# A change to a kernel

A Trainium2 kernel in raw Bass. Each change is traced through the code before it is run; then its result is given, and at the end why.

## The inputs

From the reference program:

~~~python
D_MODEL = 2048
BATCH = 1
SEQ = 512
DEPTH = 1
DEC_BATCH = 8
DEC_SEQ = 4
PAST_LEN = 4096
PAGE_SIZE = 128
D_MIX = D_MODEL
D_GLA = D_MIX // 2
GLA_HEADS = 4
GLA_DK = D_GLA // 2 // GLA_HEADS
GLA_DV = D_GLA // GLA_HEADS
GLA_RANK = 16
GLA_TAU = 16.0
GLA_CHUNK = 64
D_CONV = D_MIX // 4
CONV_W = 3
D_CM = D_MIX // 4
CM_HEADS = 4
CM_HD = D_CM // CM_HEADS
CM_CHUNK = 128
D_FF = ((8 * D_MODEL + 3 * 256 - 1) // (3 * 256)) * 256
EPS = 1e-6
IN_SIZES = (GLA_HEADS * GLA_DK, GLA_HEADS * GLA_DK, D_GLA, D_GLA, GLA_RANK,
            D_CONV, D_CONV, D_CONV, D_CM, D_CM)
D_IN = sum(IN_SIZES)
kernel_name = "hybrid_gla_shortconv_chunkmlp_step"
_drawn_inputs = setup_inputs
def setup_inputs(seed: int = 0) -> dict:
    key = jax.random.key(seed)
    ks = jax.random.split(key, 24)
    nrm = lambda k, s: jax.random.normal(k, s, dtype=jnp.float32)
    return {
        "x_prompt": nrm(ks[0], (BATCH, SEQ, D_MODEL)),
        "x_sample": nrm(ks[1], (DEC_BATCH, DEC_SEQ, D_MODEL)),
        "state_gla": nrm(ks[2], (DEPTH, DEC_BATCH, GLA_HEADS, GLA_DK, GLA_DV)),
        "state_conv": nrm(ks[3], (DEPTH, DEC_BATCH, CONV_W - 1, D_CONV)),
        "norm1_g": 1.0 + 0.05 * nrm(ks[4], (DEPTH, D_MODEL)),
        "w_in": nrm(ks[5], (DEPTH, D_MODEL, D_IN)) * D_MODEL ** -0.5,
        "w_a2": nrm(ks[6], (DEPTH, GLA_RANK, GLA_HEADS * GLA_DK)) * GLA_RANK ** -0.5,
        "b_a": 0.1 * nrm(ks[7], (DEPTH, GLA_HEADS * GLA_DK)),
        "gla_g": 1.0 + 0.05 * nrm(ks[8], (DEPTH, D_GLA)),
        "conv_w": nrm(ks[9], (DEPTH, CONV_W, D_CONV)) * CONV_W ** -0.5,
        "conv_b": 0.01 * nrm(ks[10], (DEPTH, D_CONV)),
        "cm_ln_g": 1.0 + 0.05 * nrm(ks[11], (DEPTH, D_CM)),
        "cm_ln_b": 0.01 * nrm(ks[12], (DEPTH, D_CM)),
        "cm_ws": 0.1 * nrm(ks[13], (DEPTH, CM_HEADS, CM_CHUNK, CM_CHUNK)),
        "cm_bs": 1.0 + 0.1 * nrm(ks[14], (DEPTH, CM_HEADS, CM_CHUNK)),
        "w_out": nrm(ks[15], (DEPTH, D_MIX, D_MODEL)) * D_MIX ** -0.5,
        "norm2_g": 1.0 + 0.05 * nrm(ks[16], (DEPTH, D_MODEL)),
        "w_gate": nrm(ks[17], (DEPTH, D_MODEL, D_FF)) * D_MODEL ** -0.5,
        "w_up": nrm(ks[18], (DEPTH, D_MODEL, D_FF)) * D_MODEL ** -0.5,
        "w_down": nrm(ks[19], (DEPTH, D_FF, D_MODEL)) * D_FF ** -0.5,
        "final_g": 1.0 + 0.05 * nrm(ks[20], (D_MODEL,)),
    }
def setup_inputs(seed=0):
    import zlib
    import numpy as np
    out = dict(_drawn_inputs(seed))
    spreads = {}
    factors = {'gla_g': 3.239, 'conv_b': 8.0, 'cm_ln_b': 5.759, 'cm_bs': 3.194, 'norm2_g': 2.826}
    for name, (base, spread) in spreads.items():
        noise = np.random.default_rng([zlib.crc32(name.encode()), seed]).standard_normal(out[name].shape)
        drawn = base * np.exp(spread * noise) if base else spread * noise
        out[name] = __import__('jax').numpy.asarray(drawn.astype(out[name].dtype))
    for name, factor in factors.items():
        out[name] = (out[name] * factor).astype(out[name].dtype)
    return out
~~~

## The kernel

This version passes the check below. Parts that the changes do not touch are left out, as marked.

~~~python
from contextlib import ExitStack
import concourse.bass as bass
from concourse import mybir
F32 = mybir.dt.float32
F32R = mybir.dt.float32r
I32 = mybir.dt.int32
ALU = mybir.AluOpType
ACT = mybir.ActivationFunctionType
P = 128
D = 2048
KT = D // P
TP = 512
DB, DS = 8, 4
TS = DB * DS
T = TP + TS
QB = P + DS
TH = T // 2
HEADS, DK, DV, RANK = 4, 128, 256, 16
CHUNK = 64
# ... lines 20 to 24 left out
T_Q, T_K, T_CV, T_CU, T_V, T_CONV, T_R, N_IN = 1, 5, 9, 13, 17, 25, 37, 45
HK = KT // 2
CH = HK * P
# ... lines 28 to 39 stand in the diff
C11, C22, C12, C21 = range(4)
PARTS = ((0, 0), (1, 1), (0, 1), (1, 0))
T_OF = (0, 3, 1, 2)
T_LAST = HK - 1
MIX_ORDER = list(range(HK, KT)) + list(range(HK))
# ... lines 45 to 55 left out
BLOCKS = tuple((a * TH + at, skip, w) for a in range(2)
# ... lines 57 to 61 left out
A_KINDS = ("var1", "z", "b", "mu", "var_cm", "vvt", "p", "s", "on")
V_KINDS = A_KINDS + ("kdt", "zc", "vt", "qs")
def mixer_plan():
# ... lines 65 to 70 left out
    order = [piece for c in sorted(plan) for piece in plan[c]]
    return plan, order
class Count:
    def __init__(self):
        self.n = 0
# ... lines 76 to 82 stand in the diff
            return ctx.enter_context(nc.sbuf_tensor(name, shape, dt))
        def sem(name):
            return ctx.enter_context(nc.semaphore(name))
# ... lines 86 to 93 left out
        w_hi = sb("w_hi", [P, RING, CH], F32R)
        w_lo = sb("w_lo", [P, RING, CH], F32R)
# ... lines 96 to 102 left out
        with ExitStack() as late:
            sg_hi = late.enter_context(nc.sbuf_tensor("sg_hi", [P, 3, HK, TH], F32R))
            sg_lo = late.enter_context(nc.sbuf_tensor("sg_lo", [P, 3, HK, TH], F32R))
            hst = late.enter_context(nc.sbuf_tensor("hst", [P, 4, T], F32))
            w_22 = late.enter_context(nc.sbuf_tensor("w_22", [P, CH], F32))
            w_12 = late.enter_context(nc.sbuf_tensor("w_12", [P, CH], F32))
            w_s = late.enter_context(nc.sbuf_tensor("w_s", [P, CH], F32))
        with ExitStack() as states:
# ... lines 111 to 116 stand in the diff
        vs4 = sb("vs4", [P, HEADS * DV], F32R)
        kd4 = sb("kd4", [P, HEADS * DK], F32R)
        S = sb("S", [P, HEADS, DV])
        with nc.sbuf_tensor("alw", [P, KT, P], F32R) as alw:
# ... lines 121 to 139 left out
        mxf = mix[:].rearrange("p k t -> p (k t)")
# ... lines 141 to 155 left out
        acc = [ctx.enter_context(nc.psum_tensor(f"acc{i}", [P, 2, 512], F32)) for i in range(2)]
        g01 = ctx.enter_context(nc.psum_tensor("g01", [P, 2, 512], F32))
        g23 = ctx.enter_context(nc.psum_tensor("g23", [P, 2, 512], F32))
        g = [g01[:, 0, :], g01[:, 1, :], g23[:, 0, :], g23[:, 1, :]]
        w_11, w_21 = w_raw[:, 0, :], w_raw[:, 1, :]
        pa, pb, pc, pd = acc[1], acc[0], g01, g23
        opf_hi, opf_lo = (o[:].rearrange("p k t -> p (k t)").rearrange("p (f k t) -> p f k t", f=4, k=HK)
                          for o in (op_hi, op_lo))
        xg = trf.rearrange("p (i b t) -> p i b t", i=HK, b=4)
        hid = tmp[:].rearrange("p a t -> p (a t)").rearrange("p (b t) -> p b t", b=4)
# ... lines 166 to 169 left out
        w_t = hsf[:, 4 * TH:4 * TH + CH]
# ... lines 171 to 176 stand in the diff
            return acc[t % 2][:, :, 0:TH]
# ... lines 178 to 183 left out
        w_landed = [sem(f"w_landed{i}") for i in range(RAW)]
        hi_ready = sem("hi_ready")
        lo_ready = sem("lo_ready")
# ... lines 187 to 189 left out
        op_h = sem("op_h")
        op_rdy = sem("op_rdy")
        sq_done = sem("sq_done")
        sq_add = sem("sq_add")
        chunk_done = sem("chunk_done")
        acc_free = sem("acc_free")
        inter = sem("inter")
        post_v = sem("post_v")
# ... lines 198 to 210 left out
        mix_done = sem("mix_done")
        s0_split_h = sem("s0_split_h")
        s0_split = sem("s0_split")
# ... lines 214 to 219 stand in the diff
        std_done = sem("std_done")
        rstd_ok = sem("rstd_ok")
        h_out = sem("h_out")
        h_in = [sem(f"h_in{i}") for i in range(BATCHES)]
# ... lines 224 to 228 left out
        t_rdy = sem("t_rdy")
# ... lines 230 to 256 left out
        stored = sem("stored")
        plan, order = mixer_plan()
        def number(piece):
            return order.index(piece) + 1
        def parts(kinds, piece):
            return sum(p[0] in kinds for p in order[:number(piece)])
        def landed(c, slot):
            return c * 8 - 8 * (slot % RAW)
        def done(n):
# ... lines 266 to 271 stand in the diff
            return PAIRS_H[(s - FT) // BATCHES]
        def block_of(s, idx):
            return (w_11, w_s[:], w_s[:], w_12[:], w_11 if s <= FT else w_t, w_s[:], w_22[:])[idx]
# ... lines 275 to 278 left out
        def _(sp):
            def load(slot, src, c, cols=CH):
                if not isinstance(c, int) or c >= 4:
                    sp.wait_ge(hi_ready, c - 3)
                    sp.wait_ge(lo_ready, c - 3)
                sp.dma_start(w_raw[:, slot % RAW, 0:cols], src).then_inc(w_landed[slot % RAW], 16)
# ... lines 285 to 292 left out
            for i in range(2, 8):
                load_x(i)
                if i in (3, 5):
                    load(4 + i // 4, w_in[2 + i // 4], 4 + i // 4)
            for dst, src in ((idn[:], ident), (triu[:], tri), (mA[:], maskA), (mS[2 * TS:], maskS), (bm[:], bmask),
# ... lines 298 to 303 stand in the diff
                sp.wait_ge(post_v, parts(V_KINDS, ("s", i + 2)))
                sp.dma_start(s0_dram(gla_s, i), S0[:, i % 2, :]).then_inc(s0_out[i % 2], 16)
            def load_s0(i, again=0):
                if again and i >= 2:
                    sp.wait_ge(s0_out[i % 2], 16 * (i // 2))
# ... lines 309 to 314 left out
            for c in range(6, C_OUT):
# ... lines 316 to 325 left out
                if c == S_AT[-1] + 8:
                    sp.wait_ge(post_v, parts(V_KINDS, ("p", PAIRS - 1)))
                    sp.dma_start(gla_p.rearrange("h d e -> d h e"), S[:]).then_inc(stored, 16)
                    sp.wait_ge(inter, number(("s", 9)))
# ... lines 330 to 335 stand in the diff
                elif pairs_of(s) == 4:
                    src = w_d4[4 * (s - FT - 2 * BATCHES) + j]
                else:
                    src = w_d3[4 * (s - FT) + j]
                if s == 0:
                    if j < 2:
                        sp.wait_ge(hi_ready, C_ST - 3 + j)
                        sp.wait_ge(lo_ready, C_ST - 3 + j)
# ... lines 344 to 347 left out
                else:
                    sp.wait_ge(lo_ready, split(NP * (s - 1) + 4 + j))
                sp.dma_start((w_11, w_21, w_22[:], w_12[:])[j][:, 0:columns(s)], src).then_inc(blk_in[j], 16)
            def spill_h(i):
                sp.wait_ge(acc_free, N_IN + 2 * i + 2)
                sp.dma_start(h_dram[:, 2 * i:2 * i + 2, :], hst[:, 2 * (i % 2):2 * (i % 2) + 2, :]).then_inc(h_out, 16)
            def spill_hidden(j):
                sp.wait_ge(hf_rdy, j + 1)
                for d, t in zip(hf_dram, (hf_hi, hf_lo)):
                    sp.dma_start(d.rearrange("f p j t -> p f j t")[:, :, j, :], t[:].bitcast(F32)).then_inc(hf_out, 16)
            def load_form(c, p):
                j, h, e = PAIR_AT[c], PAIRS_H[c], 4 * (c % 2)
                for d, t in zip(hf_dram, (form_hi, form_lo)):
                    sp.dma_start(t[p][:, e:e + h, :].bitcast(F32), d[HID_FORM[p], :, j:j + h, :])\
# ... lines 362 to 377 stand in the diff
            sp.wait_ge(mix_done, 8)
            sp.dma_start(conv_o, cst[:]).then_inc(stored, 16)
            for s in range(1, FT):
# ... lines 381 to 387 stand in the diff
                if s % 2 == 0 and s >= 4:
# ... lines 389 to 391 left out
            sp.wait_ge(hf_out, 32 * PAIRS_H[0])
# ... lines 393 to 458 left out
        def _(act):
            own, took = Count(), Count()
            def chain(ins):
                ins.then_inc(a_own, 1)
                act.wait_ge(a_own, own.up())
# ... lines 464 to 467 left out
            def split_hi(c, slot):
                act.wait_ge(w_landed[slot % RAW], landed(c, slot))
                if not isinstance(c, int) or c >= 6:
                    act.wait_ge(chunk_done, c - 3)
                nc.scalar.copy(w_hi[:, slot % RING, :], w_raw[:, slot % RAW, :]).then_inc(hi_ready, 1)
# ... lines 473 to 560 left out
            def evac(t):
                if T_CV <= t < T_V:
                    j = t - T_CV
                    take()
                    m = mix[:, 12 + j if t < T_CU else 4 + j, :]
                    nc.scalar.activation(m, m, ACT.Gelu).then_inc(gelu_done, 1)
# ... lines 567 to 581 stand in the diff
                if c % 2 and c > 5:
                    evac(c // 2)
# ... lines 584 to 586 left out
                if c == OSQ_AT:
                    act.wait_ge(post_v, parts(V_KINDS, ("s", 9)))
                    act.wait_ge(post_v, parts(V_KINDS, ("p", PAIRS - 1)))
                    out_squares(0)
# ... lines 591 to 599 stand in the diff
                nc.scalar.activation(tmp[:, n % 2, :], src, ACT.Square).then_inc(hsq_done, 1)
# ... lines 601 to 608 stand in the diff
                nc.scalar.copy(sg_hi[:, 1:3, i, :], xg[:, i, 2:4, :]).then_inc(sg_h, 1)
            def last_single_hi(i):
                act.wait_ge(xg_done, KT - 1 + i)
                b = slice(0, 1) if i == 0 else slice(1, 3)
# ... lines 613 to 619 stand in the diff
                return slice(s % 2, s % 2 + 1) if s < FT else slice(0, 2)
            def bank_read(s, piece):
                act.wait_ge(c_read, 4 * s + piece + (1 if s < FT else 5))
            def to_sbuf(out, bank, s, ready):
                nc.scalar.copy(out[:, sides(s)], bank[:, sides(s), 0:TH]).then_inc(ready, 1)
# ... lines 625 to 667 left out
            def finish_part(i):
# ... lines 669 to 674 left out
                act.wait_ge(part_sq, i + 1)
# ... lines 676 to 701 stand in the diff
            form_t_hi(2, 0, HK, 3 * HK + 1)
# ... lines 703 to 746 left out
        def _(pe):
# ... lines 748 to 755 left out
            def chunk(c, slot, t, par, ks, start, stop, rhs_hi=op_hi, rhs_lo=op_lo, ready=None):
                pe.wait_ge(hi_ready, c - 1)
                pe.wait_ge(lo_ready, c - 1)
                if start and not isinstance(t, int) or start and t > 2:
                    pe.wait_ge(acc_free, t - 1)
                for j, k in enumerate(ks):
                    if ready is not None:
                        ready(k)
                    last = products(par, slot, j, k, start and j == 0, stop and j == len(ks) - 1, rhs_hi, rhs_lo)
                last.then_inc(chunk_done, 1)
# ... lines 766 to 801 left out
            def piece(kind, i):
# ... lines 803 to 903 left out
                last.then_inc(inter, 1)
            for c in range(3, C_OUT):
                if c > 3:
                    t, half = c // 2, c % 2
# ... lines 908 to 925 stand in the diff
                pe.wait_ge(lo_ready, c - 1)
                fresh = idx < 2
                for q in sides:
                    out = banks[idx][:, q, 0:TH]
                    at = (q * h if len(sides) > 1 else 0)
                    for j in range(h):
                        if ready is not None:
                            ready(j)
                        w_h = w_hi[:, slot, (at + j) * P:(at + j + 1) * P]
# ... lines 935 to 941 left out
            def quad(c, n, s, first=False, second=False):
                side = (n // NP) % 2
                for idx in range(NP):
# ... lines 945 to 948 left out
                            def ready(j):
                                if j == 0:
                                    pe.wait_ge(sg_rdy, T_LAST)
                                if j == T_LAST:
                                    pe.wait_ge(sg_rdy, T_LAST + 1)
# ... lines 954 to 963 left out
# ... lines 964 to 982 stand in the diff
                        nc.tensor.matmul(pd[:, 0, 0:TH], w_hi[:, C_ST % RING, 0:P], form_hi[0][:, 0, :], start=True,
                                         stop=True, skip_group_check=True)
# ... lines 985 to 1041 left out
        def _(dve):
            own, took = Count(), Count()
            def chain(ins):
                ins.then_inc(v_own, 1)
                dve.wait_ge(v_own, own.up())
            def take():
                dve.wait_ge(a_to_v, took.up())
            def f32(ap):
                return ap.bitcast(F32)
            def split_lo(c, slot):
                dve.wait_ge(hi_ready, c - 1)
                nc.vector.tensor_tensor(w_lo[:, slot % RING, :], w_raw[:, slot % RAW, :],
                                        f32(w_hi[:, slot % RING, :]), ALU.subtract).then_inc(lo_ready, 1)
# ... lines 1055 to 1307 left out
            def evac(t):
# ... lines 1309 to 1324 left out
                elif t < T_R:
# ... lines 1326 to 1333 left out
                    if part == 2:
                        nc.vector.tensor_tensor(mix[:, 8 + i, :], mix[:, 8 + i, :], tmp[:, 0, :], ALU.mult)\
                            .then_inc(mix_done, 1)
                else:
                    i = t - T_R
                    normalised(two(tmp[:, i % 2, :]), acc[t % 2])
                    dve.wait_ge(acc_free, t + 1)
                    dve.nop().then_inc(v_to_a, 1)
# ... lines 1342 to 1358 stand in the diff
                for kind, i in plan.get(c, ()):
                    if kind in V_KINDS:
                        post(kind, i)
                if c == OSQ_AT:
                    out_square_sum(0)
# ... lines 1364 to 1372 stand in the diff
                    dve.wait_ge(h_out, 8 * m - 16)
                nc.vector.tensor_tensor(two(hst[:, m % 4, :]), acc[(N_IN + m) % 2][:, :, 0:TH], two(trunk[:, m, :]),
                                        ALU.add).then_inc(acc_free, 1)
            def add_square(n):
                before = n + 1 if n < KT else n + 2
                dve.wait_ge(hsq_done, n + 1)
                dve.wait_ge(hsq_add, before)
                nc.vector.tensor_tensor(rstd[:], rstd[:], tmp[:, n % 2, :], ALU.add).then_inc(hsq_add, 1)
# ... lines 1381 to 1386 left out
            def forms(i):
                dve.wait_ge(xg_done, 2 * i + 2)
                dve.wait_ge(sg_h, i + 1)
                nc.vector.tensor_tensor(sg_lo[:, 0, i, :], xg[:, i, 0, :], f32(sg_hi[:, 0, i, :]), ALU.subtract)
                nc.vector.tensor_tensor(sg_lo[:, 1:3, i, :], xg[:, i, 2:4, :], f32(sg_hi[:, 1:3, i, :]), ALU.subtract)\
                    .then_inc(sg_rdy, 1)
                dve.wait_ge(sg_rdy, i + 1)
                differences(xg[:, i], t_made, 3 * i)
# ... lines 1395 to 1406 left out
            def form_t_lo(f, at, end, n):
                dve.wait_ge(t_hi, n)
                nc.vector.tensor_tensor(opf_lo[:, f, at:end], xg[:, at:end, T_OF[f], :], f32(opf_hi[:, f, at:end]),
                                        ALU.subtract).then_inc(t_rdy, 1)
# ... lines 1411 to 1510 left out
            def hidden_t_lo(q):
                dve.wait_ge(ht_hi, q // 2 + 1)
                nc.vector.tensor_tensor(hf_lo[:, 3:7, :], hid, f32(hf_hi[:, 3:7, :]), ALU.subtract).then_inc(hf_rdy, 1)
            dve.wait_ge(acc_free, N_IN)
            nc.vector.memset(rstd[:], 0.0).then_inc(hsq_add, 1)
            dve.wait_ge(x_back, 16 * 4)
# ... lines 1517 to 1537 stand in the diff
                    split_lo(c + 4, c + 4)
                else:
                    if c + 4 == C_ST:
                        sum_block(0, 0)
                    block_lo(0, c + 4 - C_ST)
# ... lines 1543 to 1568 stand in the diff
            sum_block(1, 1)
# ... lines 1570 to 1642 left out
            scale(1, pb, range(0, 4, 2))
            diagonal(0, 2)
# ... lines 1645 to 1651 stand in the diff
def kernel(**inputs):
    import numpy as np
# ... lines 1654 to 1658 left out
    def tiles(w):
        k, m = w.shape
        return w.reshape(2, k // P // 2, P, m // P, P).transpose(3, 0, 2, 1, 4).reshape(m // P * 2, P, -1)
    x = np.concatenate([a["x_prompt"].reshape(TP, D), a["x_sample"].reshape(TS, D)])
    w = a["w_in"][0]
    parts, at = [], 0
# ... lines 1665 to 1670 left out
    wo = a["w_out"][0].reshape(KT, P, D)[MIX_ORDER].reshape(D, D)
    def blocks(w):
        k, m = w.shape
        return w.reshape(k // (2 * P), 2, P, m // P, P).transpose(3, 1, 2, 0, 4).reshape(m // P * 2, P, -1)
# ... lines 1675 to 1682 stand in the diff
            (("norm1_g", D), ("norm2_g", D), ("final_g", D), ("gla_g", HEADS * DV), ("conv_w", 512), ("conv_b", 512),
             ("cm_ln_g", 512), ("cm_ln_b", 512)) for j in range(a[n].size // size)]
    ws = a["cm_ws"][0]
    wsbd = np.zeros((TS, 4, TS), ws.dtype)
# ... lines 1687 to 1689 left out
    tri = ((s <= t) & (s // CHUNK == t // CHUNK)) / 16.0
    tri_s = ((s <= t) & (s // DS == t // DS))[:, :TS] / 16.0
    arrays = {
# ... lines 1693 to 1702 stand in the diff
        "wsbd": wsbd,
        "bs": a["cm_bs"][0].reshape(4 * P),
# ... lines 1705 to 1708 left out
        "maskA": np.tile(s % CHUNK <= t[:, :CHUNK], (1, HEADS)).astype(np.int32),
        "maskS": np.tile(((s <= t) & (s // DS == t // DS))[:TS, :TS], (1, HEADS)).astype(np.int32),
# ... lines 1711 to 1725 left out
~~~

## The check

Each version is built for the chip and then run in the instruction-level simulator with its race detector on. The run must end, and the outputs must be finite and agree with the reference within bounds. A version can fail by a data race, a semaphore race, a deadlock, NaN or inf, wrong values, a read of memory that it has not written, or a refusal by the build. The simulator fills memory that was never written with NaN and refuses most reads of bytes that still belong to an earlier tile.

## Change 1, to the kernel above

~~~diff
--- before.py
+++ after.py
@@ -28,12 +28,14 @@
 RING = 4
 RAW = 2
 C_OUT = 2 * N_IN
-C_ST = C_OUT + 2 * KT
 NP = 7
+HP = HK // 2
 PAIRS_H = (3, 3, 4, 4, 4, 4)
 PAIR_AT = tuple(sum(PAIRS_H[:c]) for c in range(len(PAIRS_H)))
 NCH = len(PAIRS_H)
 BATCHES = KT // 4
+C_B = C_OUT + NP * BATCHES
+C_ST = C_B + KT
 NS = FT + NCH * BATCHES
 HID_FORM = (0, 3, 6, 1, 4, 2, 5)
 TAIL = NS - BATCHES
@@ -76,7 +78,7 @@
     def up(self):
         self.n += 1
         return self.n
-def build(nc, xT, w_alr, w_in, w_out, w_gu, w_d4, w_d3, vecs, wa2, wm, wsbd, bs, s0, cbuf, ident, tri, maskA, maskS,
+def build(nc, xT, w_alr, w_in, w_oa, w_out, w_gu, w_d4, w_d3, vecs, wa2, wm, wsbd, bs, s0, cbuf, ident, tri, maskA, maskS,
           bmask, yT, gla_p, gla_s, conv_o, cmv):
     with ExitStack() as ctx:
         def sb(name, shape, dt=F32):
@@ -111,6 +113,10 @@
             s0_hi = states.enter_context(nc.sbuf_tensor("s0_hi", [P, 2, 4 * DV], F32R))
             s0_lo = states.enter_context(nc.sbuf_tensor("s0_lo", [P, 2, 4 * DV], F32R))
             qm = states.enter_context(nc.sbuf_tensor("qm", [P, DB * QB + TS], F32R))
+        with ExitStack() as late:
+            late.enter_context(nc.sbuf_tensor("mix_head", [P, KT, T], F32))
+            fa_hi = late.enter_context(nc.sbuf_tensor("fa_hi", [P, 3, HP, TH], F32R))
+            fa_lo = late.enter_context(nc.sbuf_tensor("fa_lo", [P, 3, HP, TH], F32R))
         mix = sb("mix", [P, KT, T])
         kd = sb("kd", [P, 4, HEADS * DK])
         ov = sb("ov", [3 * TS, HEADS * DV])
@@ -171,6 +177,11 @@
         sq4 = [b.rearrange("p (q t) -> p q t", q=2) for b in (tmp[:, 0, :], tmp[:, 1, :], gate, up)]
         form_hi = (sg_hi[:, 0], opf_hi[:, 0], opf_hi[:, 1], sg_hi[:, 1], opf_hi[:, 2], sg_hi[:, 2], opf_hi[:, 3])
         form_lo = (sg_lo[:, 0], opf_lo[:, 0], opf_lo[:, 1], sg_lo[:, 1], opf_lo[:, 2], sg_lo[:, 2], opf_lo[:, 3])
+        mg = mxf[:, HK * T:].rearrange("p (i b t) -> p i b t", i=HP, b=4)
+        ta_hi, ta_lo = ([o[:, f // 2, HP * (f % 2):HP * (f % 2) + HP] for f in range(4)] for o in (opf_hi, opf_lo))
+        mixform_hi = (fa_hi[:, 0], ta_hi[0], ta_hi[1], fa_hi[:, 1], ta_hi[2], fa_hi[:, 2], ta_hi[3])
+        mixform_lo = (fa_lo[:, 0], ta_lo[0], ta_lo[1], fa_lo[:, 1], ta_lo[2], fa_lo[:, 2], ta_lo[3])
+        aside = hid.rearrange("p (q r) t -> p q r t", q=2)
         h_dram = nc.dram_tensor("h_dram", (P, KT, T), F32).ap()
         hf_dram = [nc.dram_tensor(f"hf_dram{i}", (NP, P, FT // 2, TH), F32).ap() for i in range(2)]
         def accv(t):
@@ -214,6 +225,18 @@
         s0_in = [sem(f"s0_in{i}") for i in range(2)]
         s0_out = [sem(f"s0_out{i}") for i in range(2)]
         x_back = sem("x_back")
+        blk_a_in = [sem(f"blk_a_in{i}") for i in range(4)]
+        fa_h = sem("fa_h")
+        fa_rdy = sem("fa_rdy")
+        ta_made = sem("ta_made")
+        ta_h = sem("ta_h")
+        ta_rdy = sem("ta_rdy")
+        sa_made = sem("sa_made")
+        seeded_a = sem("seeded_a")
+        p5_aside = sem("p5_aside")
+        u1_aside = sem("u1_aside")
+        seeded_da = sem("seeded_da")
+        ca_read = sem("ca_read")
         hsq_done = sem("hsq_done")
         hsq_add = sem("hsq_add")
         var_done = sem("var_done")
@@ -266,6 +289,12 @@
             return C_ST + n + 1
         def split(n):
             return C_ST + n - 1
+        def done_a(n):
+            return C_OUT + n + 1
+        def split_a(n):
+            return C_OUT + n - 1
+        def block_a(idx):
+            return (w_11, w_s[:], w_s[:], w_12[:], w_11, w_s[:], w_22[:])[idx]
         def rows(b):
             return trunk[:, 4 * b:4 * b + 4, :].rearrange("p (q r) (t c) -> p q r t c", r=2, t=2)
         def pairs_of(s):
@@ -298,6 +327,16 @@
                              (wa2s, wa2), (wmm, wm), (wsb[:], wsbd), (bsb, bs.partition_broadcast(P)),
                              (cbs[:], cbuf)):
                 sp.dma_start(dst, src).then_inc(mid_in, 16)
+            def load_mix_block(s, j):
+                if s == 0:
+                    if j < 2:
+                        sp.wait_ge(hi_ready, C_OUT - 3 + j)
+                        sp.wait_ge(lo_ready, C_OUT - 3 + j)
+                elif j % 2:
+                    sp.wait_ge(sa_made, 4 * s - 1 + j // 2)
+                else:
+                    sp.wait_ge(lo_ready, split_a(NP * (s - 1) + 4 + j))
+                sp.dma_start((w_11, w_21, w_22[:], w_12[:])[j], w_oa[4 * s + j]).then_inc(blk_a_in[j], 16)
             def s0_dram(t, i):
                 return t[i // 2, i % 2]
             def store_s0(i):
@@ -330,6 +369,12 @@
                     for i in range(4):
                         sp.dma_start(trunk[:, 4 * i:4 * i + 4, :], xT[:, 4 * i:4 * i + 4, :]).then_inc(x_back, 16)
                 load(c, w_in[c - 2], c)
+                if c == C_OUT - 4:
+                    sp.wait_ge(stored, 16)
+                    for i in range(2):
+                        sp.wait_ge(s0_out[i], 16 * 4)
+                if c in (C_OUT - 3, C_OUT - 2):
+                    load_mix_block(0, c - C_OUT + 5)
             def load_block(s, j):
                 if s < FT:
                     src = w_gu[4 * s + j]
@@ -362,16 +407,19 @@
                         .then_inc(form_in[p], 16)
             def load_h(b):
                 sp.dma_start(trunk[:, 4 * b:4 * b + 4, :], h_dram[:, 4 * b:4 * b + 4, :]).then_inc(h_in[b], 16)
-            sp.wait_ge(stored, 16)
-            for i in range(2):
-                sp.wait_ge(s0_out[i], 16 * 4)
-            for c in range(C_OUT, C_ST):
-                load(c, w_out[c - C_OUT], c)
-                if c >= C_OUT + 10 and (c - C_OUT - 10) % 4 == 0:
-                    spill_h((c - C_OUT - 10) // 4)
+            load_mix_block(0, 0)
+            load_mix_block(0, 1)
+            for s in range(1, BATCHES):
+                for j in (1, 3, 0, 2):
+                    load_mix_block(s, j)
+            for c in range(C_B, C_ST):
+                load(c, w_out[c - C_B], c)
+                if c >= C_B + 7 and (c - C_B - 7) % 2 == 0:
+                    spill_h((c - C_B - 7) // 2)
                 if c in (C_ST - 4, C_ST - 3):
                     load_block(0, c - C_ST + 6)
             load_block(0, 0)
+            spill_h(5)
             load_block(0, 1)
             spill_h(6)
             spill_h(7)
@@ -381,7 +429,7 @@
                 for j in (1, 3, 0, 2):
                     load_block(s, j)
                 if s == 2:
-                    sp.wait_ge(t_rdy, 5)
+                    sp.wait_ge(t_rdy, 9)
                     sp.wait_ge(h_out, 16 * HK)
                     load_h(0)
                     load_h(1)
@@ -567,15 +615,59 @@
                 elif t >= T_R:
                     silu(t - T_R)
             def op_hi_tile(k):
-                act.wait_ge(mix_done, 8 if k < 8 else k + 1)
+                act.wait_ge(mix_done, k + 1)
+                act.wait_ge(chunk_done, C_OUT)
                 nc.scalar.copy(op_hi[:, k, :], mix[:, MIX_ORDER[k], :]).then_inc(op_h, 1)
+            def mix_single_hi():
+                act.wait_ge(mix_done, 8)
+                act.wait_ge(post_v, parts(V_KINDS, order[-1]))
+                act.wait_ge(inter, number(order[-1]))
+                act.wait_ge(stored, 16)
+                for i in range(2):
+                    act.wait_ge(s0_out[i], 16 * 4)
+                nc.scalar.copy(fa_hi[:, 0], mg[:, :, 0, :])
+                nc.scalar.copy(fa_hi[:, 1:3], mg[:, :, 2:4, :].rearrange("p i b t -> p b i t")).then_inc(fa_h, 1)
+            def mix_t_hi(f):
+                act.wait_ge(chunk_done, C_OUT - 1)
+                act.wait_ge(ta_made, 3)
+                nc.scalar.copy(ta_hi[f], mg[:, :, T_OF[f], :]).then_inc(ta_h, 1)
+            def seed_da(s):
+                nc.scalar.copy(pd[:, :, 0:TH], pb[:, :, 0:TH]).then_inc(seeded_da, 1)
+            def mix_block_hi(s, idx):
+                n = NP * s + idx
+                act.wait_ge(chunk_done, done_a(n - 4))
+                if idx == 1 and s >= 1:
+                    act.wait_ge(ca_read, 4 * (s - 1))
+                    seed_da(s - 1)
+                if idx == 4:
+                    act.wait_ge(acc_free, N_IN)
+                    if s:
+                        act.wait_ge(ca_read, 4 * (s - 1) + C22 + 1)
+                    nc.scalar.copy(pb[:, :, 0:TH], pa[:, :, 0:TH]).then_inc(seeded_a, 1)
+                if idx == 5:
+                    if s:
+                        act.wait_ge(ca_read, 4 * (s - 1) + C12 + 1)
+                    else:
+                        act.wait_ge(mix_done, KT)
+                    nc.scalar.copy(aside[:, :, 1, :], pc[:, :, 0:TH]).then_inc(p5_aside, 1)
+                if idx == 6:
+                    nc.scalar.copy(aside[:, :, 0, :], pb[:, :, 0:TH]).then_inc(u1_aside, 1)
+                if idx in (0, 3, 6):
+                    act.wait_ge(blk_a_in[(0, 0, 0, 3, 0, 0, 2)[idx]], 16 * (s + 1))
+                else:
+                    act.wait_ge(sa_made, 4 * s + (0, 1, 2, 0, 3, 4, 0)[idx])
+                nc.scalar.copy(w_hi[:, (C_OUT + n) % RING, :], block_a(idx)).then_inc(hi_ready, 1)
             for c in range(3, C_OUT):
                 act.wait_ge(chunk_done, c + 1)
-                if c == C_OUT - 1:
-                    evac(c // 2)
-                    for k in range(HK, KT):
-                        op_hi_tile(k)
-                    split_hi(c + 4, c + 4)
+                if c >= C_OUT - 4:
+                    if c % 2:
+                        evac(c // 2)
+                    mix_block_hi(0, c + 4 - C_OUT)
+                    if c == C_OUT - 4:
+                        mix_single_hi()
+                    if c == C_OUT - 2:
+                        for f in range(4):
+                            mix_t_hi(f)
                     continue
                 if c == 5:
                     early(qT[:, 1, :], accv(2))
@@ -591,9 +683,6 @@
                 split_hi(c + 4, c + 4)
                 if c + 2 in QS_AT:
                     split_s0_hi(QS_AT.index(c + 2))
-                if c == C_OUT - 2:
-                    for k in range(HK):
-                        op_hi_tile(k)
             def square(src, n):
                 if n >= 2:
                     act.wait_ge(hsq_add, n if n < KT else n + 1)
@@ -601,8 +690,6 @@
             def residual_out(m):
                 act.wait_ge(acc_free, N_IN + m + 1)
                 nc.scalar.mul(trunk[:, m, :], hst[:, m % 4, :], vec[:, V_G2 + m:V_G2 + m + 1]).then_inc(xg_done, 1)
-                if m < KT - 2:
-                    square(hst[:, m % 4, :], m)
             def single_hi(i):
                 act.wait_ge(xg_done, 2 * i + 2)
                 nc.scalar.copy(sg_hi[:, 0, i, :], xg[:, i, 0, :])
@@ -613,7 +700,7 @@
                 t = slice(0, 1) if i == 0 else slice(2, 4)
                 nc.scalar.copy(sg_hi[:, b, T_LAST, :], xg[:, T_LAST, t, :]).then_inc(sg_h, 1)
             def form_t_hi(f, at, end, made):
-                act.wait_ge(chunk_done, C_ST - 1 if f < 2 else C_ST)
+                act.wait_ge(chunk_done, C_B if f < 2 else C_ST)
                 act.wait_ge(t_made, made)
                 nc.scalar.copy(opf_hi[:, f, at:end], xg[:, at:end, T_OF[f], :]).then_inc(t_hi, 1)
             def sides(s):
@@ -676,26 +763,45 @@
                 for q in range(2):
                     m = KT - 4 + 2 * q + r
                     nc.scalar.mul(y[:, q, :], y[:, q, :], vec[:, V_GF + m:V_GF + m + 1]).then_inc(y_scaled, 1)
+            for s in range(BATCHES):
+                for idx in range(NP):
+                    if s or idx >= 4:
+                        mix_block_hi(s, idx)
+                    if s == 1:
+                        op_hi_tile(HK + idx)
+                    if s == 2 and idx == 0:
+                        op_hi_tile(KT - 1)
             load_tables(ACT.Sqrt)
-            for c in range(C_OUT, C_ST):
+            split_hi(C_B, C_B)
+            act.wait_ge(chunk_done, done_a(NP * BATCHES - 3))
+            act.wait_ge(ca_read, 4 * (BATCHES - 1))
+            seed_da(BATCHES - 1)
+            for c in range(C_B + 1, C_B + 4):
+                act.wait_ge(chunk_done, c - 3)
+                split_hi(c, c)
+            for c in range(C_B, C_ST):
                 act.wait_ge(chunk_done, c + 1)
-                i, s = divmod(c - C_OUT, 4)
-                if c == C_ST - 2:
-                    form_t_hi(0, 0, HK, 3 * T_LAST + 1)
-                if s % 2:
-                    residual_out(2 * i + s // 2)
-                if c in (C_ST - 3, C_ST - 1):
-                    last_single_hi(int(c == C_ST - 1))
+                m = c - C_B
+                residual_out(m)
+                if m >= KT - 2:
+                    last_single_hi(m - KT + 2)
                 if c + 4 < C_ST:
                     split_hi(c + 4, c + 4)
                 else:
                     block_hi(0, c + 4 - C_ST)
-                if s == 0 and i:
-                    single_hi(i - 1)
-                if c == C_ST - 3:
-                    square(hst[:, 2, :], KT - 2)
-                if c == C_ST - 2:
-                    form_t_hi(1, 0, T_LAST, 3 * T_LAST)
+                if m < KT - 1:
+                    square(hst[:, m % 4, :], m)
+                if m % 2 and m < KT - 2:
+                    single_hi(m // 2)
+                if m == 10:
+                    form_t_hi(0, 0, 4, 3 * 4)
+                    form_t_hi(1, 0, 4, 3 * 4)
+                if m == 13:
+                    form_t_hi(0, 4, 6, 3 * 6)
+                    form_t_hi(1, 4, 6, 3 * 6)
+                if m == KT - 2:
+                    form_t_hi(1, 6, T_LAST, 3 * T_LAST)
+                    form_t_hi(0, 6, HK, 3 * T_LAST + 1)
             form_t_hi(1, T_LAST, HK, 3 * T_LAST + 3)
             block_hi(0, 4)
             square(hst[:, 3, :], KT - 1)
@@ -908,18 +1014,51 @@
                     chunk(c, c, t, t, range(HK * half, HK * (half + 1)), half == 0, half == 1)
                 for kind, i in plan.get(c, ()):
                     piece(kind, i)
-            def op_ready(base):
-                def ready(k):
-                    if k % 2 == 0:
-                        pe.wait_ge(op_rdy, base + k + 2)
-                return ready
+            banks = (pa, pc, pb, pa, pb, pc, pd)
+            def mix_product(s, idx):
+                n = NP * s + idx
+                slot = (C_OUT + n) % RING
+                pe.wait_ge(hi_ready, C_OUT + n - 1)
+                pe.wait_ge(lo_ready, C_OUT + n - 1)
+                for q in range(2):
+                    out = banks[idx][:, q, 0:TH]
+                    for j in range(HP):
+                        at = (q * HP + j) * P
+                        w_h, w_l = w_hi[:, slot, at:at + P], w_lo[:, slot, at:at + P]
+                        x_h, x_l = mixform_hi[idx][:, j, :], mixform_lo[idx][:, j, :]
+                        for i, (w, x) in enumerate(((w_h, x_h), (w_h, x_l), (w_l, x_h))):
+                            last = nc.tensor.matmul(out, w, x, start=idx < 2 and j == 0 and i == 0,
+                                                    stop=j == HP - 1 and i == 2, skip_group_check=True)
+                last.then_inc(chunk_done, 1)
+            pe.wait_ge(fa_rdy, 1)
+            for s in range(BATCHES):
+                for idx in range(NP):
+                    if idx == 0 and s == 0:
+                        pe.wait_ge(acc_free, N_IN - 1)
+                        pe.wait_ge(hi_ready, C_OUT - 1)
+                        for q in range(2):
+                            nc.tensor.matmul(pd[:, q, 0:TH], w_hi[:, C_OUT % RING, 0:P], mixform_hi[0][:, 0, :],
+                                             start=True, stop=True, skip_group_check=True)
+                    elif idx == 0:
+                        pe.wait_ge(ca_read, 4 * (s - 1) + C11 + 1)
+                    elif idx == 1 and s:
+                        pe.wait_ge(ca_read, 4 * (s - 1) + C12 + 1)
+                    elif idx == 2:
+                        pe.wait_ge(seeded_a, s + 1)
+                    elif idx == 4:
+                        pe.wait_ge(u1_aside, s + 1)
+                    elif idx == 5:
+                        pe.wait_ge(p5_aside, s + 1)
+                    elif idx == 6:
+                        pe.wait_ge(seeded_da, s + 1)
+                    if s == 0 and idx in (1, 2, 4, 6):
+                        pe.wait_ge(ta_rdy, (1, 2, 4, 6).index(idx) + 1)
+                    mix_product(s, idx)
+            pe.wait_ge(op_rdy, KT + HK)
             with pe.Fori(0, KT // 2) as i:
-                for s in range(4):
-                    half = s % 2
-                    chunk(i * 4 + (C_OUT + s), C_OUT + s, i * 2 + (N_IN + s // 2), N_IN + s // 2,
-                          range(HK * half, HK * (half + 1)), half == 0, half == 1,
-                          ready=op_ready(KT) if s < 2 else None)
-            banks = (pa, pc, pb, pa, pb, pc, pd)
+                for s in range(2):
+                    pe.wait_ge(ca_read, 4 * (BATCHES - 1) + (C11, C22)[s] + 1)
+                    chunk(i * 2 + (C_B + s), C_B + s, i * 2 + (N_IN + s), N_IN + s, range(HK, KT), True, True)
             def product(c, n, sides, h, e=0, ready=None):
                 slot, idx = (C_ST + n) % RING, n % NP
                 pe.wait_ge(hi_ready, c - 1)
@@ -964,19 +1103,17 @@
                     if second and idx == 1:
                         pe.wait_ge(std_done, 1)
                     if first and idx == 1:
-                        pe.wait_ge(t_rdy, 1)
+                        pe.wait_ge(t_rdy, 6)
                     if first and idx == 2:
                         def ready(j):
-                            if j == 0:
-                                pe.wait_ge(t_rdy, 2)
                             if j == T_LAST:
-                                pe.wait_ge(t_rdy, 3)
+                                pe.wait_ge(t_rdy, 7)
                     if first and idx in (3, 5):
                         pe.wait_ge(sg_rdy, T_LAST + 2)
                     if first and idx == 4:
-                        pe.wait_ge(t_rdy, 4)
+                        pe.wait_ge(t_rdy, 8)
                     if first and idx == 6:
-                        pe.wait_ge(t_rdy, 5)
+                        pe.wait_ge(t_rdy, 9)
                     if first and idx == 0:
                         pe.wait_ge(hi_ready, C_ST - 1)
                         pe.wait_ge(sg_rdy, 1)
@@ -1342,17 +1479,85 @@
                     dve.wait_ge(silu_r, i + 1)
                     nc.vector.tensor_tensor(mix[:, i, :], mix[:, i, :], tmp[:, i % 2, :], ALU.mult)\
                         .then_inc(mix_done, 1)
+            def mix_block_lo(s, idx):
+                n = NP * s + idx
+                slot = (C_OUT + n) % RING
+                dve.wait_ge(hi_ready, split_a(n))
+                nc.vector.tensor_tensor(w_lo[:, slot, :], block_a(idx), f32(w_hi[:, slot, :]), ALU.subtract)\
+                    .then_inc(lo_ready, 1)
+            def mix_sum(s, i):
+                if i == 0:
+                    dve.wait_ge(blk_a_in[1], 16 * (s + 1))
+                    dve.wait_ge(blk_a_in[2], 16 * (s + 1))
+                    if s:
+                        dve.wait_ge(lo_ready, split_a(NP * s - 2))
+                    out, x, y, op = w_s, w_21, w_22, ALU.add
+                elif i == 1:
+                    dve.wait_ge(lo_ready, split_a(NP * s + 1))
+                    out, x, y, op = w_s, w_s, w_11, ALU.subtract
+                elif i == 2:
+                    out, x, y, op = w_11, w_11, w_21, ALU.subtract
+                else:
+                    dve.wait_ge(blk_a_in[3], 16 * (s + 1))
+                    dve.wait_ge(lo_ready, split_a(NP * s + 2))
+                    out, x, y, op = w_s, w_12, w_s, ALU.subtract
+                nc.vector.tensor_tensor(out[:, :], x[:, :], y[:, :], op).then_inc(sa_made, 1)
+            def mix_forms():
+                dve.wait_ge(fa_h, 1)
+                nc.vector.tensor_tensor(fa_lo[:, 0], mg[:, :, 0, :], f32(fa_hi[:, 0]), ALU.subtract)
+                for b in (1, 2):
+                    last = nc.vector.tensor_tensor(fa_lo[:, b], mg[:, :, b + 1, :], f32(fa_hi[:, b]), ALU.subtract)
+                last.then_inc(fa_rdy, 1)
+                dve.wait_ge(fa_rdy, 1)
+                nc.vector.tensor_tensor(mg[:, :, 0:2, :], mg[:, :, 1::2, :], mg[:, :, 0:2, :], ALU.subtract)\
+                    .then_inc(ta_made, 1)
+                dve.wait_ge(ta_made, 1)
+                nc.vector.tensor_tensor(mg[:, :, 3, :], mg[:, :, 3, :], mg[:, :, 0, :], ALU.subtract).then_inc(ta_made, 1)
+                dve.wait_ge(ta_made, 2)
+                nc.vector.tensor_tensor(mg[:, :, 2, :], mg[:, :, 2, :], mg[:, :, 3, :], ALU.subtract).then_inc(ta_made, 1)
+            def mix_t_lo(f):
+                dve.wait_ge(ta_h, f + 1)
+                nc.vector.tensor_tensor(ta_lo[f], mg[:, :, T_OF[f], :], f32(ta_hi[f]), ALU.subtract).then_inc(ta_rdy, 1)
+            def mix_outputs(s, piece):
+                y = rows(s)
+                dve.wait_ge(chunk_done, done_a(NP * s + (3, 4, 5, 6)[piece]))
+                if piece == C11:
+                    out, bank = y[:, :, 0, 0, :], pa
+                elif piece == C22:
+                    dve.wait_ge(seeded_da, s + 1)
+                    out, bank = y[:, :, 1, 1, :], pb
+                elif piece == C12:
+                    out, bank = y[:, :, 0, 1, :], pc
+                else:
+                    out, bank = y[:, :, 1, 0, :], pd
+                nc.vector.tensor_tensor(out, out, bank[:, :, 0:TH], ALU.add).then_inc(ca_read, 1)
+            def mix_summands(s):
+                y = rows(s)
+                dve.wait_ge(ca_read, 4 * s + C22 + 1)
+                dve.wait_ge(u1_aside, s + 1)
+                dve.wait_ge(p5_aside, s + 1)
+                chain(nc.vector.tensor_tensor(y[:, :, :, 1, :], y[:, :, :, 1, :], aside, ALU.add))
             def op_lo_tile(k):
-                dve.wait_ge(op_h, KT + k + 1)
+                dve.wait_ge(op_h, HK + k + 1)
                 nc.vector.tensor_tensor(op_lo[:, k, :], mix[:, MIX_ORDER[k], :], f32(op_hi[:, k, :]), ALU.subtract)\
                     .then_inc(op_rdy, 1)
             for c in range(3, C_OUT):
                 dve.wait_ge(chunk_done, c + 1)
-                if c == C_OUT - 1:
-                    evac(c // 2)
-                    for k in range(HK, KT):
-                        op_lo_tile(k)
-                    split_lo(c + 4, c + 4)
+                if c >= C_OUT - 4:
+                    if c % 2:
+                        evac(c // 2)
+                    if c == C_OUT - 4:
+                        mix_sum(0, 0)
+                    mix_block_lo(0, c + 4 - C_OUT)
+                    if c == C_OUT - 4:
+                        mix_forms()
+                    if c == C_OUT - 3:
+                        mix_sum(0, 1)
+                        mix_sum(0, 2)
+                    if c == C_OUT - 2:
+                        mix_sum(0, 3)
+                        for f in range(4):
+                            mix_t_lo(f)
                     continue
                 if c % 2 and c > 5:
                     evac(c // 2)
@@ -1364,9 +1569,6 @@
                 split_lo(c + 4, c + 4)
                 if c + 2 in QS_AT:
                     split_s0_lo(QS_AT.index(c + 2))
-                if c == C_OUT - 2:
-                    for k in range(HK):
-                        op_lo_tile(k)
             def residual(m):
                 dve.wait_ge(acc_free, N_IN + m)
                 if m % 2 == 0 and m >= 4:
@@ -1517,21 +1719,51 @@
             dve.wait_ge(stored, 16)
             for i in range(2):
                 dve.wait_ge(s0_out[i], 16 * 4)
-            for c in range(C_OUT, C_ST):
+            for s in range(BATCHES):
+                for idx in range(NP):
+                    if idx == 0 and s:
+                        mix_outputs(s - 1, C11)
+                    if idx == 1 and s:
+                        mix_outputs(s - 1, C12)
+                    if idx == 2 and s:
+                        mix_outputs(s - 1, C21)
+                    if s or idx >= 4:
+                        mix_block_lo(s, idx)
+                    if idx == 0 and s:
+                        mix_outputs(s - 1, C22)
+                        mix_sum(s, 0)
+                        mix_summands(s - 1)
+                    if idx == 1 and s:
+                        mix_sum(s, 1)
+                        mix_sum(s, 2)
+                    if idx == 3 and s:
+                        mix_sum(s, 3)
+                    if s == 1:
+                        op_lo_tile(HK + idx)
+                    if s == 2 and idx == 0:
+                        op_lo_tile(KT - 1)
+            last = BATCHES - 1
+            split_lo(C_B, C_B)
+            mix_outputs(last, C11)
+            split_lo(C_B + 1, C_B + 1)
+            mix_outputs(last, C22)
+            mix_summands(last)
+            split_lo(C_B + 2, C_B + 2)
+            mix_outputs(last, C12)
+            split_lo(C_B + 3, C_B + 3)
+            mix_outputs(last, C21)
+            dve.wait_ge(ca_read, 4 * BATCHES)
+            for c in range(C_B, C_ST):
                 dve.wait_ge(chunk_done, c + 1)
-                i, s = divmod(c - C_OUT, 4)
-                m = 2 * i + s // 2
-                if c == C_ST - 2:
-                    form_t_lo(0, 0, HK, 1)
-                if s % 2:
-                    residual(m)
-                if m == KT - 2 and s % 2:
+                m = c - C_B
+                residual(m)
+                if m == KT - 2:
                     dve.wait_ge(acc_free, N_IN + KT - 1)
                     dve.nop().then_inc(c_read, 1)
-                if c == C_ST - 1:
+                if m == KT - 1:
                     break
-                if c == C_ST - 3:
-                    forms(i - 1)
+                if m == KT - 2:
+                    forms(m // 2 - 1)
                     last_single_lo(0)
                     last_difference(0, 1, 0, 1)
                 if c + 4 < C_ST:
@@ -1543,26 +1775,35 @@
                     if c + 4 == C_ST + 1:
                         sum_block(0, 1)
                         sum_block(0, 2)
-                if s == 1 and i and c < C_ST - 3:
-                    forms(i - 1)
-                if s % 2 == 0 and m:
+                if m:
                     add_square(m - 1)
+                if m % 2 == 0 and 0 < m < KT - 2:
+                    forms(m // 2 - 1)
+                if m == 10:
+                    form_t_lo(0, 0, 4, 1)
+                    form_t_lo(1, 0, 4, 2)
+                if m == 13:
+                    form_t_lo(0, 4, 6, 3)
+                    form_t_lo(1, 4, 6, 4)
+                if m == KT - 2:
+                    form_t_lo(1, 6, T_LAST, 5)
+                    form_t_lo(0, 6, HK, 6)
             dve.wait_ge(acc_free, N_IN + KT)
             dve.nop().then_inc(c_read, 7)
-            form_t_lo(1, 0, T_LAST, 2)
             last_single_lo(1)
             last_difference(1, 3, 1, 2)
             last_difference(3, 3, 0, 3)
             last_difference(2, 2, 3, 4)
-            form_t_lo(1, T_LAST, HK, 3)
+            form_t_lo(1, T_LAST, HK, 7)
             block_lo(0, 3)
             block_lo(0, 4)
             sum_block(0, 3)
-            form_t_lo(2, 0, HK, 4)
+            form_t_lo(2, 0, HK, 8)
             block_lo(0, 5)
+            add_square(KT - 2)
             add_square(KT - 1)
             block_lo(0, 6)
-            form_t_lo(3, 0, HK, 5)
+            form_t_lo(3, 0, HK, 9)
             block_lo(1, 0)
             sum_block(1, 0)
             block_lo(1, 1)
@@ -1645,7 +1886,7 @@
             scale(1, pb, range(4, NV_OUT, 2))
             dve.wait_ge(factor_psum, 3)
             scale(0, pc, range(0, NV_OUT, 2))
-INS = ("xT", "w_alr", "w_in", "w_out", "w_gu", "w_d4", "w_d3", "vecs", "wa2", "wm", "wsbd", "bs", "s0", "cbuf",
+INS = ("xT", "w_alr", "w_in", "w_oa", "w_out", "w_gu", "w_d4", "w_d3", "vecs", "wa2", "wm", "wsbd", "bs", "s0", "cbuf",
        "ident", "tri", "maskA", "maskS", "bmask")
 OUTS = (("yT", (P, KT, T)), ("gla_p", (HEADS, DK, DV)), ("gla_s", (HEADS, 2, P, 4 * DV)),
         ("conv_o", (P, 4, 2 + 2 * DB)), ("cmv", (P, 4, TS)))
@@ -1675,8 +1916,7 @@
     gu = np.stack([a["w_gate"][0].reshape(D, FT, P), a["w_up"][0].reshape(D, FT, P)], axis=2).reshape(D, 2 * DFF)
     wgu = blocks(gu)[np.arange(4 * FT).reshape(FT, 4)[:, [0, 2, 3, 1]].reshape(-1)]
     wd = a["w_down"][0].reshape(FT // 2, 2, P, BATCHES, 2, 2, P)
-    def down_blocks(c):
-        part = wd[PAIR_AT[c]:PAIR_AT[c] + PAIRS_H[c]]
+    def down_blocks(part):
         y = np.stack([part[:, k, :, :, :, r, :] for r, k in ((0, 0), (1, 0), (1, 1), (0, 1))])
         return y.transpose(3, 0, 2, 4, 1, 5).reshape(4 * BATCHES, P, -1)
     cols = [feature_major(a[n].reshape(-1, size))[:, :, j] for n, size in
@@ -1693,10 +1933,11 @@
         "xT": feature_major(x),
         "w_alr": wal.reshape(KT, P, RANK).transpose(1, 0, 2),
         "w_in": win,
-        "w_out": tiles(wo),
+        "w_oa": down_blocks(wo[:D // 2].reshape(HP, 2, P, BATCHES, 2, 2, P)),
+        "w_out": tiles(wo)[1::2],
         "w_gu": wgu,
-        "w_d4": np.concatenate([down_blocks(c) for c in range(2, NCH)]),
-        "w_d3": np.concatenate([down_blocks(c) for c in range(2)]),
+        "w_d4": np.concatenate([down_blocks(wd[PAIR_AT[c]:PAIR_AT[c] + PAIRS_H[c]]) for c in range(2, NCH)]),
+        "w_d3": np.concatenate([down_blocks(wd[PAIR_AT[c]:PAIR_AT[c] + PAIRS_H[c]]) for c in range(2)]),
         "vecs": np.concatenate(cols, axis=1),
         "wa2": np.concatenate([a["w_a2"][0], a["w_a2"][0], a["b_a"][:1]]),
         "wm": ws.transpose(2, 0, 1).reshape(P, 4 * P),
~~~

### Trace

1. The diff, hunk by hunk.
 - Constants: `HP = 4`; `C_B = C_OUT + NP * BATCHES`; `C_ST = C_B + KT`.
 - `build` and `INS` gain `w_oa`. New SBUF `fa_hi`, `fa_lo` sit behind a placeholder the size of `mix`.
 - Views `mg`, `ta_hi/lo`, `mixform_hi/lo`, `aside`.
 - Twelve new semaphore names: `blk_a_in`, `fa_*`, `ta_*`, `sa_made`, `seeded_*`, `*_aside`, `ca_read`.
 - Helpers `done_a`, `split_a`, `block_a`.
 - SP: `load_mix_block`, the waits on `stored`/`s0_out` moved to c = C_OUT-4, a shorter `w_out` loop, spills re-timed.
 - ACT: `mix_single_hi`, `mix_t_hi`, `mix_block_hi`, a new tail, and a residual loop of one chunk per output tile.
 - PE: seven products per batch in pa, pb, pc, pd, then `Fori` with two chunks per trip.
 - DVE: `mix_sum`, `mix_forms`, `mix_outputs`, `mix_summands`, `op_lo_tile`, and re-timed forms.
 - Host: `w_oa` blocks, `w_out` becomes `tiles(wo)[1::2]`.

2. Numbers. N_IN = 45, so C_OUT = 90, C_B = 90 + 28 = 118, C_ST = 134. RING = 4, RAW = 2. Product n of the new phase has chunk number 90+n and ready count `split_a(n)` = 89+n, which continues `hi_ready >= c - 1`. Counts of `hi_ready`, `lo_ready` and `chunk_done` stay contiguous.

3. The forms. `mg` covers mix tiles 8..15, with b = 0..3 the two time halves of an even and an odd tile. `fa_hi` takes b0, b2, b3, after `mix_done` 8 and after the last mixer piece. `mix_forms` waits `fa_h` 1, then makes b0 = b1-b0, b1 = b3-b1, b3 = b3-b0, b2 = b2-b3, with waits between dependent operations. In the first, b1 is read for b0 before b1 is overwritten in stream order. `T_OF` (0, 3, 1, 2) selects them in product order. Values close.

4. Does `fa` land on live bytes? It takes 3*4*272*4 = 13056 bytes per partition, twice, over `kd`, `ov` and the like. `mix_single_hi` waits the last `post_v`, the last `inter`, `stored` 16 and both `s0_out` 64. The exact addresses depend on omitted lines; the printed waits cover the mixer users.

5. First block handoff. SP loads blocks 2 and 3 at c = 87 and 88, then blocks 0 and 1 after `hi_ready`/`lo_ready` 87 and 88, which are the splits of chunks 88 and 89. ACT asks for `blk_a_in[0]` 16 for idx 0; DVE asks for blocks 1 and 2 in `mix_sum(0, 0)`. Sums 1..4 meet idx 1, 2, 4, 5. No cycle is visible here. Whether all mixer pieces finish early enough for the SP wait at c = 86 depends on omitted plan lines.

6. Banks and hand-offs in batch 0. Product 0 goes to pa, `seeded_a` copies pa to pb before product 2, `u1_aside` precedes product 4, and `seeded_da` copies pb to pd after `done_a(4)`. In batch 1, ACT runs `seed_da(0)` before it waits `sa_made` 5, and DVE's C22 output waits `seeded_da` 1 before `mix_sum(1, 0)`. So that apparent cycle opens. `ca_read` counts run C11, C22, C12, C21 as 1, 2, 3, 4, matching the constants. `aside` is rewritten only after `ca_read` 3, which follows `mix_summands`.

7. `op_hi[:, 8..15]` is the second half of the flat operand, opf 2 and 3; `ta_hi` uses opf 0 and 1. Disjoint, so writing tiles during batch 1 does not disturb the products. `form_t_hi` for f < 2 waits `chunk_done` 118, when all products are done.

8. The return to plain chunks: ACT runs `split_hi(C_B, C_B)`. Its first line is `act.wait_ge(w_landed[slot % RAW], landed(c, slot))`, with `return c * 8 - 8 * (slot % RAW)`. Is that count still tied to the loads? For c = 2 it gives 16, for c = 3 it gives 24-8 = 16, for c = 88 it gives 704 = 44*16. The formula counts one load per two chunk numbers, from chunk 2.

9. What increments `w_landed`? `load` does, in `sp.dma_start(w_raw[:, slot % RAW, 0:cols], src).then_inc(w_landed[slot % RAW], 16)`. The new blocks for chunks 90..117 go through `load_mix_block`, which ends in `.then_inc(blk_a_in[j], 16)`. So those 28 chunk numbers add nothing to `w_landed`.

10. By hand: after chunk 89 each `w_landed` stands at 704. `load(118, ...)` lifts slot 0 to 720. `landed(118, 118)` = 944. Even all sixteen loads of 118..133, eight per slot, reach only 704 + 128 = 832. The later loads also need `hi_ready` at c - 3, so they stop early: load 121 needs `hi_ready` 118, while chunk 118's split is the 117th. Old c = 90 needed 720, the very next load, so the passing code leaves no spare 224. `landed` is not in the diff.

11. Consequences: ACT stops at `split_hi(118)`. It never reaches `seed_da(BATCHES - 1)`, so PE waits `seeded_da` 4 at product 27, DVE waits `hi_ready` for chunk 118, and SP waits at `load(121)`. No engine can supply the missing increments.

12. The PE loop beyond. `chunk(i * 2 + (C_B + s), C_B + s, ...)` passes a fixed slot, 118 or 119, i.e. ring slots 2 and 3, while the splits of 120 and 121 write slots 0 and 1. Trip 1 would read slots 2 and 3, unordered against the splits of 122 and 123. That is a data race on its own, but it lies after the stuck wait and is not reached.

13. Ranking: the wait for 944 on a semaphore that can reach at most 832 is met on every schedule, ahead of the ring mismatch. Steps 3 to 7 show no earlier race in the printed lines. The forecast is a hang at the first `split_hi` of the shortened `w_out` phase.

Verdict before the run: it deadlocks (chance of passing: 3 in 100).

### Result

The version failed with a data race.

~~~text
RaceCondition: Single-core race (core 0)
READ(w_12) without proper synchronization with prior op WRITE(w_12) that updates blk_a_in3 to 32, but this READ only waited on blk_a_in3 >= 16. The prior op is SDMA packets on HWDGE queue of SP (qSPDynamicHW) engines 0,1,2,3,4,5,6,7,8,9,10,11,12,13,14,15 (#142 on engine 0).
Prior Instruction I-403 :  SP DMACopy wait:S[sa_made]>=4 out=[dt.float32@w_12_set:[[1024, 128], [1, 1024]]] in=[dt.float32@w_oa_set+917504:[[1024, 128], [1, 1024]]] queue=qSPDynamicHW mode=Copy oob_is_err=True cce_op=AluOpType.bypass single_packet=False ant_dge_precooked=True  update:S[blk_a_in3]+=16
Current Instruction I-1911 : ACT TensorCopy wait:S[blk_a_in3]>=16 out=[dt.float32r@w_hi_set+1024:[[4096, 128], [1, 1024]]] in=[dt.float32@w_12_set:[[1024, 128], [1, 1024]]]  update:S[hi_ready]++1
~~~

## Trying a fix

The prior op is SP's load of block (1, 3) into `w_12`, raising `blk_a_in3` to 32 after `sa_made` 4; the reader is ACT's split of product 3, waiting for 16. In batches 1 to 3, `mix_sum(s, 3)` follows `mix_block_lo(s, 3)`, so count 4s + 4 covers both readers. The change's batch 0 calls `mix_sum(0, 3)` at c = 88, before the splits at 89. A repair can put count 4 after them; moving the sum keeps one rule for every batch. Steps 10 and 12 also hold: `landed(118, 118)` is 944 where `load` gives 720, a surplus of 8 * 28, and a two-chunk trip repeats ring slots 2 and 3. Counts from C_B must drop 224, and a trip must span four chunks.

~~~diff
--- before.py
+++ after.py
@@ -285,5 +285,6 @@
             return sum(p[0] in kinds for p in order[:number(piece)])
         def landed(c, slot):
-            return c * 8 - 8 * (slot % RAW)
+            skipped = C_B - C_OUT if isinstance(c, int) and c >= C_B else 0
+            return (c - skipped) * 8 - 8 * (slot % RAW)
         def done(n):
             return C_ST + n + 1
@@ -1056,8 +1057,9 @@
                     mix_product(s, idx)
             pe.wait_ge(op_rdy, KT + HK)
-            with pe.Fori(0, KT // 2) as i:
-                for s in range(2):
-                    pe.wait_ge(ca_read, 4 * (BATCHES - 1) + (C11, C22)[s] + 1)
-                    chunk(i * 2 + (C_B + s), C_B + s, i * 2 + (N_IN + s), N_IN + s, range(HK, KT), True, True)
+            with pe.Fori(0, KT // 4) as i:
+                for s in range(4):
+                    if s < 2:
+                        pe.wait_ge(ca_read, 4 * (BATCHES - 1) + (C11, C22)[s] + 1)
+                    chunk(i * 4 + (C_B + s), C_B + s, i * 4 + (N_IN + s), N_IN + s % 2, range(HK, KT), True, True)
             def product(c, n, sides, h, e=0, ready=None):
                 slot, idx = (C_ST + n) % RING, n % NP
@@ -1556,7 +1558,8 @@
                         mix_sum(0, 2)
                     if c == C_OUT - 2:
-                        mix_sum(0, 3)
                         for f in range(4):
                             mix_t_lo(f)
+                    if c == C_OUT - 1:
+                        mix_sum(0, 3)
                     continue
                 if c % 2 and c > 5:
~~~

`sa_made` 4 now follows DVE's low split of product 3, which follows ACT's high split, and only product 5 needs that sum, so no cycle arises. Chunks 118 and 119 wait for 720, the next load of each slot. Four trips of four chunks use ring slots 2, 3, 0, 1 and alternate the two banks. The risk is a further fault in the unexecuted tail, in overlaid `hst` and `sg_lo` or the re-timed forms, where some lines are left out. Chance of passing: 72 in 100.

The patched version failed with a semaphore race.

~~~text
SemaphoreRace: DVE (I-17458) waits for semaphore $167 h_out >= 16, which can be met by SP (I-449) (incremented it to 16) and also by SP (I-457) (incremented it to 32): on hardware the wait may pass after either.
~~~

### A second try, on top of the first

The `w_12` race is gone, the wait for 944 no longer blocks, and a fault that they hid shows. In `residual(4)` DVE waits for `h_out` 16, `spill_h(0)`'s count; `spill_h(1)` raises it to 32. `spill_h(1)` waits for `acc_free` N_IN + 4, met by `residual(3)`, before that wait. The old loop spilled every fourth load, so a later load, behind the first spill on each ring, had landed and been split before the next spill. The change spills every second: `spill_h(1)` follows `load(127)`, whose `hi_ready` 124 covers chunk 125, loaded before `spill_h(0)`. Nothing orders the increments. Later pairs repeat this. Each spill must follow its predecessor's full count; a wait in `spill_h` supplies that for all, and keeps the change's placement.

~~~diff
--- before.py
+++ after.py
@@ -397,4 +397,6 @@
             def spill_h(i):
                 sp.wait_ge(acc_free, N_IN + 2 * i + 2)
+                if i:
+                    sp.wait_ge(h_out, 16 * i)
                 sp.dma_start(h_dram[:, 2 * i:2 * i + 2, :], hst[:, 2 * (i % 2):2 * (i % 2) + 2, :]).then_inc(h_out, 16)
             def spill_hidden(j):
~~~

Before `spill_h(i)` is issued only i spills exist, so SP's wait for 16 * i can be met by nothing else, and the new increment comes after all those that DVE's wait counts. A spill issued earlier completes without any later SP step, so no cycle arises, and the total of 128 stays. The risk is another fault later on, in the re-timed forms or the first hidden product, which the omitted lines leave partly unchecked. Chance of passing: 77 in 100.

The patched version passed the check.

The run confirms both tries together, though not on a chip; no hunk ran alone. The `spill_h` wait cures the `h_out` race, giving up overlap between spills. "Each spill must follow" is too strong: `acc_free` N_IN + 16 already put `spill_h(7)` after the last counting wait. Waiting for `acc_free` N_IN + 2i + 3 for spills 1 to 6 would do too. "Nothing orders the increments" holds only across engines.

## Why change 1 failed

A buffer's refill must be ordered after every reader of the old contents; the code and the message decide this. Before the change, the block phase's `sum_block(0, 3)` followed `block_lo(0, 3)`.

For a wait for at least a count, an increment it leaves out that could help to meet it in place of one it counts must follow that wait or all the increments it counts.

A chip could be harmed: the Trainium skill describes engines as unsynchronized, so idx 3 could be split from batch 1's weights (not run).

The trace in hindsight. Step 5 is true as far as it goes, but it stopped too early. It checked that blocks arrive, saying "Sums 1..4 meet idx 1, 2, 4, 5. No cycle is visible here", and did not ask when their buffers are refilled. No step visited `load_mix_block(1, 3)`.

Step 13's "no earlier race in the printed lines" is therefore false.

The counts of steps 8 to 10 and the stuck `split_hi(118)` of step 11 hold. That is a real second fault, later in the run; with the count lowered by 224, the first try's run went on to the spills. One detail of step 11 is false, "SP waits at `load(121)`": chunk 118's split would be the 117th, so `hi_ready` stops at 116, and SP would already wait at `load(120)`, which needs 117.

Step 12's slot mismatch also follows from the arguments, though the `products` body is left out, so it is likely, and it was not run alone. The patched version does not have it: four chunks per trip match RING.

Step 1 noted "spills re-timed", and no later step compared the new spacing with the `h_out` waits. Asking what orders `spill_h(1)` against the wait in `residual(4)` would have shown the race of the second run.

To carry over. When a change streams blocks through one reused buffer, list every reader of each load and check that the refill is ordered after all of them. Do this separately for the first batch where, as here, its steps are issued in a different order from the later batches. When it moves DMAs that share a semaphore closer together, check again what orders each increment against every wait that does not count it.
